# A change to a kernel

A Trainium2 kernel in raw Bass. Each change is traced through the code before it is run; then its result is given, and at the end why.

## The inputs

From the reference program:

~~~python
D_MODEL = 2048
BATCH = 1
SEQ = 1024
DEPTH = 1
DEC_BATCH = 1
DEC_SEQ = 64
PAST_LEN = 128
CHUNK = 64
D_SSM = D_MODEL // 2
D_ATT = D_MODEL // 2
D_INNER = D_SSM + D_ATT
SSM_GROUP = 16
N_GROUPS = D_SSM // SSM_GROUP
STATE_DIM = 64
HEAD_DIM = 128
N_HEADS = D_ATT // HEAD_DIM
Q_BLOCK = 128
D_PROJ = 2 * D_SSM + 4 * D_ATT + N_HEADS
EPS = 1e-6
F_BIAS_INIT = 3.0
DT_MIN = 0.001
DT_MAX = 0.1
kernel_name = "hymba_s5_fox_streaming_encoder"
~~~

The reference program's inputs, by name, type and shape:

~~~text
x_prompt: float32 [1, 1024, 2048]
x_sample: float32 [1, 64, 2048]
cache_k: float32 [1, 1, 128, 8, 128]
cache_v: float32 [1, 1, 128, 8, 128]
cache_logf: float32 [1, 1, 128, 8]
state_ssm_re: float32 [1, 1, 64, 64]
state_ssm_im: float32 [1, 1, 64, 64]
norm_gain: float32 [1, 2048]
w_in: float32 [1, 2048, 6152]
b_f: float32 [1, 8]
q_norm_gain: float32 [1, 128]
k_norm_gain: float32 [1, 128]
ssm_log_dt: float32 [1, 64]
ssm_a_re: float32 [1, 64, 64]
ssm_a_im: float32 [1, 64, 64]
ssm_b_re: float32 [1, 64, 64, 16]
ssm_b_im: float32 [1, 64, 64, 16]
ssm_c_re: float32 [1, 64, 16, 64]
ssm_c_im: float32 [1, 64, 16, 64]
ssm_d: float32 [1, 64, 16]
w_glu: float32 [1, 1024, 1024]
b_glu: float32 [1, 1024]
ssm_out_norm: float32 [1, 1024]
att_out_norm: float32 [1, 1024]
w_out: float32 [1, 2048, 2048]
~~~

## The kernel

This version passes the check below. Parts that the changes do not touch are left out, as marked.

~~~python
import math
from contextlib import ExitStack
import concourse.bass as bass
import concourse.mybir as mybir
D_MODEL, SEQ, DEC, PAST = 2048, 1024, 64, 128
D_SSM = D_ATT = 1024
NH, HD = 8, 128
NG, GC, NP = 64, 16, 64
D_PROJ = 2 * D_SSM + 4 * D_ATT + NH
EPS = 1e-6
P = 128
TOK = SEQ + DEC
KT = D_MODEL // P
TT = SEQ // P + 1
# ... lines 15 to 20 left out
PIECE = 2
# ... lines 22 to 26 left out
CW = 384
COLS = ((0, CW), (CW, CW), (2 * CW, TOK - 2 * CW))
# ... lines 29 to 31 left out
def build_kernel(nc, x_prompt, x_sample, cache_k, cache_v, cache_logf, state_ssm_re, state_ssm_im,
# ... lines 33 to 40 left out
    V, S, G, T = nc.vector, nc.scalar, nc.gpsimd, nc.tensor
# ... lines 42 to 54 left out
    def pool_of(stack):
        def sb(name, shape, dt=f32):
            return stack.enter_context(nc.sbuf_tensor(name, shape, dt))
# ... lines 58 to 65 left out
        def then(self, ins):
            self.eng.wait_ge(self.sem, self.step(ins))
# ... lines 68 to 80 left out
    ys_s = scratch("ys_s", [D_SSM, TOK])
# ... lines 82 to 85 left out
    with ctx:
        sb = pool_of(ctx)
        ident = sb("ident", [P, P])
        identb = sb("identb", [P, P], bf16)
        maskb = sb("maskb", [P, P], bf16)
        ones = sb("ones", [P, P])
# ... lines 92 to 98 left out
        GB = ctx.enter_context(nc.psum_tensor("GB", [P, 3 * 512], f32))
        TB = ctx.enter_context(nc.psum_tensor("TB", [P, 5 * 512], f32))
        def group(bank, b, p=slice(0, P)):
            return bank[p, 512 * b:512 * b + COLS[b][1]]
        def cols(a, b):
            return a[:, COLS[b][0]:COLS[b][0] + COLS[b][1]]
        def halves(bank, a, p=slice(0, P)):
            return ((bank[p, 0:1024].rearrange("p (b c) -> p b c", b=2)[:, :, 0:CW],
                     a[:, 0:2 * CW].rearrange("p (b c) -> p b c", b=2)), (group(bank, 2, p), cols(a, 2)))
        class Weights:
# ... lines 109 to 118 left out
            def split_hi(self, m, s, loads):
                S.wait_ge(self.w_in[s % RAW], 16 * loads)
                S.wait_ge(self.mm, m + 1)
                S.copy(whi[:, s % SPL], wraw[:, s % RAW]).then_inc(self.hi, 1)
# ... lines 123 to 148 left out
        with ExitStack() as st:
# ... lines 150 to 193 left out
            with nc.Block() as block:
                @block.sync
                def _(sp):
# ... lines 197 to 199 left out
                    sp.dma_start(gain[:], norm_gain[0:1, :].to_broadcast([P, D_MODEL])).then_inc(ld_gain, 16)
# ... lines 201 to 212 left out
                    for i, a in enumerate((ssm_c_re, ssm_c_im)):
                        for q in range(4):
                            for g in range(2):
                                src = a[0].rearrange("(q r g) c p -> q g r c p", q=4, g=2)[q, g]
                                sp.dma_start(cin[:, 4 * i + q, g * NP:(g + 1) * NP],
                                             src).then_inc(ld_c, 16)
# ... lines 219 to 225 left out
                    for m in range(1, TT):
                        if m >= 2:
                            sp.wait_ge(x_t, 4 * (m - 1))
                        src = x_prompt[0, m * P:(m + 1) * P] if m < TT - 1 else x_sample[0]
                        sp.dma_start(xt[0:rows[m], m % 2], src).then_inc(ld_x[m % 2], 16)
                    sp.wait_ge(e["t_ev"], 2)
                    sp.dma_start(logf_prompt[0, 0].rearrange("(m p) h -> p m h", p=P), lt[:, 0:TT - 1]).then_inc(e["out"], 16)
                    sp.dma_start(logf_sample[0, 0], lt[0:DEC, TT - 1]).then_inc(e["out"], 16)
# ... lines 234 to 240 left out
                def _(pool):
# ... lines 242 to 252 left out
                    G.tensor_copy(identb[:], ident[:]).then_inc(ident_done, 1)
                @block.scalar
                def _(act):
                    act.wait_ge(ident_done, 2)
                    o = Order(act, "act_order")
                    def x_square(m):
# ... lines 259 to 267 left out
                        S.activation(ssq[0:n, m, 2:3], ssq[0:n, m, 0:1], ACT.Sqrt).then_inc(sqrt_done, 1)
# ... lines 269 to 294 left out
                def _(pe):
# ... lines 296 to 303 left out
                    def tiles(m):
# ... lines 305 to 339 left out
                    ins.then_inc(e["t_mm"], 1)
                @block.vector
                def _(dve):
# ... lines 343 to 382 left out
                    V.tensor_copy(pin[:, 2].rearrange("r (g p) -> r g p", g=2),
                                  ldt[:].unsqueeze(2).to_broadcast([32, 2, NP])).then_inc(dt_bc, 1)
# ... lines 385 to 491 left out
                    dve.wait_ge(e["t_mm"], 1)
                    V.tensor_copy(lt[:, 0:TT - 1], TB[:, 0:64].rearrange("p (m h) -> p m h", h=NH)).then_inc(e["t_ev"], 1)
                    V.tensor_copy(lt[0:DEC, TT - 1], TB[0:DEC, 64:72]).then_inc(e["t_ev"], 1)
                    V.tensor_copy(lfs[:, 0:PAST], TB[0:NH, 512:512 + PAST]).then_inc(e["cum"], 1)
                    V.tensor_copy(lfs[:, PAST:], fx[:, SEQ:TOK]).then_inc(e["cum"], 1)
                    dve.wait_ge(e["one"], 1)
                    V.tensor_tensor_scan(cum[:, 0:SEQ], one8, fx[:, 0:SEQ], 0.0, ALU.mult, ALU.add).then_inc(e["cum"], 1)
                    dve.wait_ge(e["cum"], 3)
                    V.tensor_tensor_scan(cum[:, SEQ:], one8[:, 0:PAST + DEC], lfs, 0.0, ALU.mult, ALU.add).then_inc(e["cum"], 1)
# ... lines 501 to 516 left out
        with ExitStack() as st:
# ... lines 518 to 565 left out
            with nc.Block() as block:
# ... lines 567 to 589 left out
                def _(act):
# ... lines 591 to 596 left out
                    def take_u(tile, ready, count):
                        act.wait_ge(W.done[0], tile + 1)
                        S.copy(cols(UZ, 0), group(GB, 0)).then_inc(e["ga"], 1)
                        act.wait_ge(W.mm, ready)
                        S.copy(cols(UZ, 2), group(GB, 2)).then_inc(e["ga"], count)
                    def body(j, at, last):
                        for s in range(HP if last else 0, NPC):
                            m = number(j, s)
                            if s == at["first"]:
                                act.wait_ge(e["ls_mm"], j + 1)
                                S.copy(LS[:, 0:4], TB[:, 0:512].rearrange("p (a b) -> p a b", a=4)).then_inc(e["ls_act"], 1)
                            if s == HP - 1:
                                take_u(2 * j + 1, W.multiplied(m), 1)
                            if s == NPC - 1:
# ... lines 611 to 613 left out
                                for b in range(3):
# ... lines 615 to 618 left out
                                    S.activation(cols(zs, b), group(GB, b), ACT.Silu).then_inc(e["ga"], 1)
# ... lines 620 to 661 left out
                            if s == at["y"]:
                                act.wait_ge(e["y_mm"], j + 1)
                                S.copy(Y[:, 0:3], TB[:, 3 * 512:3 * 512 + 3 * SC].rearrange("p (g c) -> p g c", g=3))
                                S.copy(Y[:, 6:8], TB[:, 0:2 * SC].rearrange("p (g c) -> p g c", g=2)).then_inc(e["y_act"], 1)
# ... lines 666 to 671 left out
                            if s == at["z"]:
# ... lines 673 to 680 left out
                                act.dma_start(zg_s[ds(j * P, P), :], U[:, 0:TOK]).then_inc(e["zg_out"], 16)
# ... lines 682 to 702 left out
                def _(dve):
# ... lines 704 to 736 left out
                    def take_u(tile):
                        dve.wait_ge(W.done[1], tile + 1)
                        V.tensor_copy(cols(UZ, 1), group(GB, 1)).then_inc(e["gd"], 1)
# ... lines 740 to 837 left out
                def _(pool):
                    o = Order(pool, "pool_ssm")
                    PO = 32
                    def prepare(j):
# ... lines 842 to 851 left out
                        G.tensor_tensor(GR[:, 1], GT[:, 0], GT[:, 1], ALU.add).then_inc(e["g_ready"], 1)
# ... lines 853 to 872 left out
                    def scan(j):
# ... lines 874 to 877 left out
                        G.tensor_tensor(M2[:, 1], SS[:, 1], th, ALU.mult).then_inc(e["m2_done"], 1)
                        pool.wait_ge(e["scan_done"], 2 * j + 1)
                        G.tensor_tensor(M2[:, 0], M1[:, 0], th, ALU.mult).then_inc(e["p2_done"], 1)
                        pool.wait_ge(e["p1_done"], j + 1)
                        h4 = lambda t, i, g: t[g * NP:(g + 1) * NP, i].rearrange("p (q c) -> p q c", q=4)
                        G.tensor_tensor(H[0:NP, 0::2, 1:HC], h4(SS, 0, 0), h4(M2, 1, 0), ALU.add).then_inc(e["h_pool"], 1)
# ... lines 884 to 892 left out
                def _(pe):
                    pe.wait_ge(e["zero_done"], 3)
                    W.credit("pe")
                    def body(j, at, last):
                        for s in range(HP if last else 0, NPC):
# ... lines 898 to 965 left out
                            if s == at["yt"]:
                                pe.wait_ge(e["y_act"], j + 1)
                                pe.wait_ge(e["y_dve"], j + 1)
                                for g in range(8):
                                    T.transpose(TB[:, 512 + g * P:512 + (g + 1) * P], Y[:, g, 0:NB], ident[:])
                                    ins = T.transpose(TB[0:NBS, 3 * 512 + g * P:3 * 512 + (g + 1) * P], Y[:, g, NB + 1:SC], ident[:])
                                ins.then_inc(e["yt_mm"], 1)
                            if s == at["z"]:
                                pe.wait_ge(e["yt_act"], j + 1)
                                pe.wait_ge(e["yt_dve"], j + 1)
                                for t in range(L):
                                    T.transpose(TB[:, 512 + t * P:512 + (t + 1) * P], UC[:, t * P:(t + 1) * P], ident[:])
                                for t in range(L):
                                    ins = T.transpose(TB[:, t * NBS:(t + 1) * NBS], UCS[0:NBS, t * P:(t + 1) * P],
                                                      ident[0:NBS, 0:NBS])
                                ins.then_inc(e["z_mm"], 1)
                                pe.wait_ge(e["fb_ready"], j + 1)
                                T.transpose(TB[0:16, 4 * 512:4 * 512 + P], FB[:], ident[:]).then_inc(e["fin_mm"], 1)
# ... lines 984 to 989 left out
        SQ, SQA = sb("SQ", [P, TOK]), sb("SQA", [P, TOK])
        with ExitStack() as st:
            sbp = pool_of(st)
            QR, KR, VR, ZR = (sbp(n, [P, TOK]) for n in ("QR", "KR", "VR", "ZR"))
            QN, KN = sbp("QN", [P, TOK]), sbp("KN", [P, TOK])
            VT = sbp("VT", [P, TT, P])
            KO = sbp("KO", [P, TT, P])
            NCB = sbp("NCB", [P, CT])
            PR = sbp("PR", [P, SEQ])
            PT = sbp("PT", [P, SEQ])
# ... lines 1000 to 1005 left out
            names = ("ga", "gd", "sq", "ss_mm", "rt", "qn_r", "qn", "kn", "kpt_mm", "kpt", "s_mm", "nmx", "exp", "pn",
                     "pt_mm", "pt_act", "pt_dve", "o_mm", "y", "v_mm", "v_act", "v_dve", "k_mm", "k_act", "k_dve",
                     "in", "zhi", "zlo", "zs_in", "sig", "y1", "yg", "sqg", "sqs", "ys_out", "k_out", "v_out", "y_out", "ysq", "sqa", "init", "qg", "rr")
            e = {n: sem("att_" + n) for n in names}
            KG = D_SSM // P
            GP = KG // PIECE
            ZH, ZL = XH[:, 0:KG], XL[:, 0:KG]
            YH, YL = XH, XL
            SG, QG, ZG, ZS = QR, KR, VR, KO[:].rearrange("p m d -> p (m d)")[:, 0:TOK]
# ... lines 1015 to 1021 stand in the diff
            NCH = D_MODEL // P
            HPC = KG // PIECE
            NPO = 2 * HPC
            GLU0 = NH * NPC
            OUT0 = GLU0 + KG * GP
# ... lines 1027 to 1033 stand in the diff
                return OUT0 + n * NPO + s
            def out_k(s):
                return KG + PIECE * s if s < HPC else PIECE * (s - HPC)
            def raw(slot):
# ... lines 1038 to 1044 left out
            SS_AT = {9: (0, 4), 20: (1, 7)}
            RT_AT = {9: 0, 20: 1}
            REC = 8
            REC_AT = ((11, 12, 13, 14, 15, 16, 17, 18), (22, 22, 23, 23, 25, 25, 26, 26))
# ... lines 1049 to 1057 stand in the diff
                return ROWS[at.index(s)], at.index(s)
            with nc.Block() as block:
                @block.sync
                def _(sp):
                    with sp.Fori(0, NH) as h:
                        for s in range(NPC):
                            col = h * P + 2 * D_SSM + D_ATT * (s // 8)
                            W.load(sp, h * NPC + s, s, col, PIECE * (s % 8))
                    def glu_piece(s):
                        W.load(sp, GLU0 + s, s, s // GP * P, PIECE * (s % GP), w_glu_v)
# ... lines 1068 to 1070 left out
                    def load_ya(k):
                        sp.wait_ge(W.mm, W.multiplied(GLU0 - NPC // 4 + (KG + k) // PIECE))
                        sp.wait_ge(e["y_out"], 16 * (k + 1))
                        sp.dma_start(raw(XL[:, KG + k]), ya_s[k * P:(k + 1) * P, :]).then_inc(yain[k], 16)
                    def load_ys(k):
                        sp.wait_ge(W.mm, W.multiplied(OUT0 - GP + k // PIECE))
                        sp.wait_ge(e["ys_out"], 16 * (k + 1))
                        sp.dma_start(raw(XL[:, k]), ys_s[k * P:(k + 1) * P, :]).then_inc(ysin[k], 16)
# ... lines 1079 to 1084 left out
                    for s in range(RAW, KG * GP):
                        glu_piece(s)
                        if s - RAW < KG - 1:
                            load_ya(s - RAW)
                    for s in range(NPO):
                        out_load(0, s)
                        if s >= HPC:
                            for k in range(PIECE * (s - HPC), min(PIECE * (s - HPC + 1), KG - 1)):
# ... lines 1093 to 1097 left out
                def _(pool):
                    G.memset(SQA[:], 0.0).then_inc(e["init"], 1)
                    pool.wait_ge(e["init"], 1)
                    def part(h, gemm, att, ha):
                        if att:
                            pool.wait_ge(e["y"], NR * (ha + 1))
                            stand(pool, "pool")
                            if gemm:
                                pool.dma_start(ya_s[ds(ha * P, P), :], ZR[:]).then_inc(e["y_out"], 16)
                            pool.wait_ge(e["ysq"], ha + 1)
                            G.tensor_tensor(SQA[:], SQA[:], (SQ if gemm else QG)[:], ALU.add).then_inc(e["sqa"], 1)
                            pool.wait_ge(e["sqa"], ha + 1)
                        if gemm:
# ... lines 1111 to 1114 left out
                            G.tensor_copy(QN[:], QR[:]).then_inc(e["qn"], 1)
# ... lines 1116 to 1119 left out
                            for dst, src in ((CK[:], cache_k[0, 0]), (CV[:], cache_v[0, 0])):
                                pool.dma_start(dst, src.rearrange("t h d -> t (h d)")[:, ds(h * P, P)]).then_inc(e["in"], 16)
                            pool.dma_start(NCB[:], nc_s[ds(h, 1), :].to_broadcast([P, CT])).then_inc(e["in"], 16)
                            for n, src, po, so in (("v", VT, v_prompt, v_sample), ("k", KO, k_prompt, k_sample)):
# ... lines 1124 to 1126 left out
                                pool.dma_start(po[0, 0].rearrange("(m p) h d -> p m (h d)", p=P)[:, :, ds(h * P, P)],
                                               src[:, 0:TT - 1]).then_inc(e[n + "_out"], 16)
                                pool.dma_start(so[0, 0].rearrange("p h d -> p (h d)")[:, ds(h * P, P)],
                                               src[0:DEC, TT - 1]).then_inc(e[n + "_out"], 16)
                    part(0, True, False, None)
                    with pool.Fori(1, NH) as h:
# ... lines 1133 to 1156 stand in the diff
                        if turn is not None:
                            pool.wait_ge(f[f"o_out{b}"], 32 * turn)
                            stand(pool, "pool")
                        pool.dma_start(XO[b][:, 0:TT - 1], x_prompt[0].rearrange("(m p) n -> p m n", p=P)[:, :, ds(n * P, P)]
# ... lines 1161 to 1166 stand in the diff
                    def store(n, b):
                        pool.wait_ge(f["add"], 2 * n + 2)
                        stand(pool, "pool")
                        pool.dma_start(y_prompt[0].rearrange("(m p) n -> p m n", p=P)[:, :, ds(n * P, P)], XO[b][:, 0:TT - 1]
# ... lines 1171 to 1177 stand in the diff
                    with pool.Fori(0, NCH // 2 - 1) as i:
                        for b in range(2):
                            store(2 * i + b, b)
                            residual(2 * i + b + 2, b, i + 1)
                            join(2 * i + b + 1, 1 - b)
# ... lines 1183 to 1188 left out
                def _(act):
# ... lines 1190 to 1194 left out
                    def square_glu(n):
                        act.wait_ge(e["yg"], n + 1)
                        if n:
                            act.wait_ge(e["sqs"], n)
                        if n == KG - 1:
                            act.wait_ge(e["sqa"], NH)
                        S.activation(QG[:], SG[:], ACT.Square).then_inc(e["sqg"], 1)
                    def split_z(k):
                        act.wait_ge(zin[k], 16)
                        S.copy(ZH[:, k], raw(XL[:, k])).then_inc(e["zhi"], 1)
                    def split_ya(k):
                        if k < KG - 1:
                            act.wait_ge(yain[k], 16)
                            S.activation(YH[:, KG + k], raw(XL[:, KG + k]), ACT.Copy, scale=vec[:, 24 + k:25 + k]).then_inc(f["yahi"], 1)
                        else:
                            act.wait_ge(e["y"], NR * NH)
                            S.activation(YH[:, KG + k], ZR[:], ACT.Copy, scale=vec[:, 24 + k:25 + k]).then_inc(f["yahi"], 1)
                    def split_ys(k):
                        if k < KG - 1:
                            act.wait_ge(ysin[k], 16)
                            S.activation(YH[:, k], raw(XL[:, k]), ACT.Copy, scale=vec[:, 16 + k:17 + k]).then_inc(f["yshi"], 1)
                        else:
                            act.wait_ge(e["yg"], KG)
                            act.wait_ge(W.mm, W.multiplied(OUT0 - 1))
                            S.activation(YH[:, k], SG[:], ACT.Copy, scale=vec[:, 16 + k:17 + k]).then_inc(f["yshi"], 1)
                    def part(h, gemm, att, ha):
                        last = isinstance(h, int) and h == NH - 1
                        for s in range(NPC):
# ... lines 1223 to 1230 stand in the diff
                                    act.wait_ge(e["ys_out"], 16 * n)
                                for b in range(3):
                                    if b < 2:
                                        act.wait_ge(W.done[b], 4 * NH + n + 1)
                                    else:
                                        act.wait_ge(W.mm, W.multiplied(NH * NPC + s))
                                    S.activation(cols(SG, b), group(GB, b), ACT.Sigmoid, bias=vec[:, 8 + n:9 + n]
                                                 ).then_inc(e["sig"], 1)
                                table(ACT.Exp)
                            if gemm and s in (7, 15, 23):
# ... lines 1241 to 1244 left out
                                S.copy(cols(raw, 0), group(GB, 0)).then_inc(e["ga"], 1)
                                act.wait_ge(W.mm, W.multiplied(h * NPC + s))
                                S.copy(cols(raw, 2), group(GB, 2)).then_inc(e["ga"], 1)
                            if gemm and s == NPC - 1:
                                if att:
                                    act.wait_ge(e["y_out"], 16 * h)
                                for b in range(3):
# ... lines 1252 to 1255 left out
                                    S.activation(cols(ZR, b), group(GB, b), ACT.Silu).then_inc(e["ga"], 1)
                            if gemm:
# ... lines 1258 to 1262 left out
                            if gemm and s in RT_AT:
                                w = RT_AT[s]
                                table(ACT.Sqrt)
                                act.wait_ge(e["ss_mm"], 2 * h + w + 1)
                                S.activation(SQ[:, 0:SEQ], TB[:, 0:SEQ], ACT.Sqrt, bias=epsc[:], scale=1.0 / HD)
                                S.activation(SQ[:, SEQ:TOK], TB[:, 4 * 512 + P:4 * 512 + P + DEC], ACT.Sqrt, bias=epsc[:],
                                             scale=1.0 / HD).then_inc(e["rt"], 1)
# ... lines 1270 to 1276 left out
                            if att and s == KPT_AT:
                                act.wait_ge(e["kpt_mm"], ha + 1)
                                S.copy(KPT[:], TB[:, 1024:1024 + PAST]).then_inc(e["kpt"], 1)
                            if att and s in T_AT:
                                i, p = row_at(s, T_AT)
                                act.wait_ge(e["pt_mm"], NR * ha + p + 1)
                                if i < NR - 1:
                                    b = min(i + 1, 4) * P
                                    S.copy(PT[:, 0:b], TB[:, 1024:1024 + b]).then_inc(e["pt_act"], 1)
                                else:
                                    S.copy(PT[:, 0:DEC], TB[:, 1024:1024 + DEC])
                                    S.copy(PT[0:DEC, P:P + DEC], TB[0:DEC, 1024 + P:1024 + P + DEC]).then_inc(e["pt_act"], 1)
                            if gemm and s in SQ_AT:
# ... lines 1290 to 1294 left out
                                elif att:
                                    act.wait_ge(e["kn"], h)
                                    act.wait_ge(e["sqa"], ha)
                                S.activation(SQ[:], raw[:], ACT.Square).then_inc(e["sq"], 1)
                            if att and s == YSQ_AT:
                                act.wait_ge(e["y"], NR * (ha + 1))
                                if gemm:
                                    act.wait_ge(e["kn"], h + 1)
                                else:
                                    act.wait_ge(e["sqs"], KG - 1)
                                S.activation((SQ if gemm else QG)[:], ZR[:], ACT.Square).then_inc(e["ysq"], 1)
                            if gemm and s == KT_AT:
                                act.wait_ge(e["k_mm"], h + 1)
# ... lines 1308 to 1313 stand in the diff
                                square_glu(s // GP - 1)
                            if gemm and s == NPC - 2:
                                table(ACT.Silu)
                            if gemm and s == VT_AT:
                                act.wait_ge(e["v_mm"], h + 1)
                                act.wait_ge(e["v_out"], 32 * h)
                                S.copy(VT[:, 0:4], TB[:, 1024:1536].rearrange("p (m d) -> p m d", m=4))
                                S.copy(VT[0:DEC, TT - 1], TB[0:DEC, 4 * 512:4 * 512 + P]).then_inc(e["v_act"], 1)
# ... lines 1322 to 1325 left out
                        part(h, True, True, h - 1)
                    o.leave(NH - 2)
                    part(NH - 1, True, True, NH - 2)
# ... lines 1329 to 1353 stand in the diff
                    with act.Fori(1, NCH - 1) as n:
                        out_chunk(n)
                    out_chunk(NCH - 1)
                @block.vector
                def _(dve):
# ... lines 1359 to 1364 left out
                    def gate_glu(n):
                        dve.wait_ge(e["sig"], 3 * n + 3)
                        dve.wait_ge(e["zs_in"], 32 * (n + 1))
# ... lines 1368 to 1373 stand in the diff
                    def rest_ya(k):
                        dve.wait_ge(f["yahi"], k + 1)
                        V.scalar_tensor_tensor(YL[:, KG + k], raw(XL[:, KG + k]) if k < KG - 1 else ZR[:], vec[:, 24 + k:25 + k],
                                               YH[:, KG + k].bitcast(f32), ALU.mult, ALU.subtract).then_inc(f["yalo"], 1)
                    def rest_ys(k):
                        dve.wait_ge(f["yshi"], k + 1)
                        V.scalar_tensor_tensor(YL[:, k], raw(XL[:, k]) if k < KG - 1 else SG[:], vec[:, 16 + k:17 + k],
                                               YH[:, k].bitcast(f32), ALU.mult, ALU.subtract).then_inc(f["yslo"], 1)
                    def part(h, gemm, att, ha):
                        last = isinstance(h, int) and h == NH - 1
                        for s in range(NPC):
# ... lines 1385 to 1392 stand in the diff
                                if s == 7 and att:
                                    dve.wait_ge(e["qn"], h)
                                V.tensor_copy(cols(raw, 1), group(GB, 1)).then_inc(e["gd"], 1)
                            if gemm:
                                m = s + SPL
# ... lines 1398 to 1405 stand in the diff
                                dve.wait_ge(e["o_mm"], NR * ha + p + 1)
                                V.tensor_tensor(ZR[:, i * P:i * P + n], TB[:, 4 * 512:4 * 512 + n], ZR[:, i * P:i * P + n],
                                                ALU.mult).then_inc(e["y"], 1)
                            if att and s in S_AT:
                                i, p = row_at(s, S_AT)
                                w, n = keys(i)
                                c = 0 if i < NR - 1 else SEQ
# ... lines 1413 to 1420 left out
                                o.then(V.reciprocal(rrec[0:n], rsum[0:n]))
# ... lines 1422 to 1426 left out
                            for w in range(2):
                                for x, at in enumerate(REC_AT[w]):
                                    if gemm and at == s:
                                        if x == 0:
# ... lines 1431 to 1436 stand in the diff
                                V.scalar_tensor_tensor(KN[:], KR[:], vec[:, 33:34], SQ[:], ALU.mult, ALU.mult).then_inc(e["kn"], 1)
                            if gemm and s == KT_AT:
                                dve.wait_ge(e["k_mm"], h + 1)
                                dve.wait_ge(e["k_out"], 32 * h)
                                V.tensor_copy(KO[:, 4:8], TB[:, 512:1024].rearrange("p (m d) -> p m d", m=4)).then_inc(e["k_dve"], 1)
                            if gemm and s == VT_AT:
# ... lines 1443 to 1449 left out
                    o.leave(NH - 2)
                    part(NH - 1, True, True, NH - 2)
                    part(None, False, True, NH - 1)
# ... lines 1453 to 1480 stand in the diff
                            dve.wait_ge(f["bc"], 6)
                        else:
                            dve.wait_ge(f["ot"], n)
                            stand(dve, "dve")
                        for (src, dst), (_, r) in zip(halves(TB, TM), halves(TB, RB[0])):
                            V.tensor_tensor(dst, src, r, ALU.mult).then_inc(f["es"], 1)
                    def add_residual(n, b, turn):
                        dve.wait_ge(f["t_mm"], n + 1)
                        dve.wait_ge(f[f"x_in{b}"], 32 * turn)
                        stand(dve, "dve")
                        V.tensor_tensor(XO[b][0:DEC, TT - 1], XO[b][0:DEC, TT - 1], TB[0:DEC, 2 * 512:2 * 512 + P],
# ... lines 1492 to 1502 stand in the diff
                            if s == HPC - 1:
                                take_att(n, b)
                            if s == NPO - 1:
# ... lines 1506 to 1513 stand in the diff
                    with dve.Fori(0, NCH // 2 - 1) as i:
                        out_chunk(2 * i + 1, 1, i + 1)
                        out_chunk(2 * i + 2, 0, i + 1)
# ... lines 1517 to 1519 left out
                def _(pe):
                    W.credit("pe")
                    def part(h, gemm, att, ha):
                        for s in range(NPC):
                            if gemm:
# ... lines 1525 to 1534 left out
                            else:
                                def free(b):
                                    if s == 0:
                                        pe.wait_ge(e["ga"], 9 * NH - 2 + b)
                                    else:
                                        pe.wait_ge(e["sig"], s // GP * 3 - 2 + b)
                                if s < GP:
                                    pe.wait_ge(e["zlo"], PIECE * (s + 1))
                                W.multiply(GLU0 + s, s, PIECE * (s % GP), s % GP == 0, s % GP == GP - 1, ZH, ZL,
                                           free=free if s % GP == 0 else None)
                            if gemm and s - 1 in RT_AT:
                                pe.wait_ge(e["rt"], 2 * h + RT_AT[s - 1] + 1)
                            if att and s in O_AT:
# ... lines 1548 to 1558 left out
                                else:
                                    T.matmul(O, CV[:], PT[:, 0:DEC], start=True, stop=False)
                                    ins = T.matmul(O, VT[0:DEC, TT - 1], PT[0:DEC, P:P + DEC], start=False, stop=True)
                                ins.then_inc(e["o_mm"], 1)
                            if att and s in S_AT:
# ... lines 1564 to 1580 left out
                                else:
# ... lines 1582 to 1584 left out
                                    T.matmul(TB[0:DEC, PAST:w], q, KN[:, SEQ:TOK], start=True, stop=False)
                                    ins = T.matmul(TB[0:DEC, PAST:w], identb[0:DEC, 0:DEC], maskb[0:DEC, 0:DEC],
                                                   start=False, stop=True)
                                ins.then_inc(e["s_mm"], 1)
                            if att and s == KPT_AT:
                                pe.wait_ge(e["in"], 48 * (ha + 1))
                                pe.wait_ge(e["pt_act"], NR * ha + sum(t < s for t in T_AT))
                                T.transpose(TB[:, 1024:1024 + PAST], CK[:], ident[:]).then_inc(e["kpt_mm"], 1)
                            if att and s in T_AT:
# ... lines 1594 to 1600 left out
                                if i < NR - 1:
                                    for b in range(i + 1):
                                        ins = T.transpose(TB[:, 1024 + b * P:1024 + (b + 1) * P], PR[:, b * P:(b + 1) * P], ident[:])
                                else:
                                    stand(pe, "pe")
                                    T.transpose(TB[:, 1024:1024 + DEC], PR[0:DEC, 0:PAST], ident[0:DEC, 0:DEC])
                                    ins = T.transpose(TB[0:DEC, 1024 + P:1024 + P + DEC], PR[0:DEC, PAST:w], ident[0:DEC, 0:DEC])
                                ins.then_inc(e["pt_mm"], 1)
                            if gemm and s in SS_AT:
# ... lines 1610 to 1614 left out
                                for c, d, n in ((0, 0, 512), (512, 512, 512), (SEQ, 4 * 512 + P, DEC)):
                                    ins = T.matmul(TB[:, d:d + n], ones[:], SQ[:, c:c + n], start=True, stop=True)
                                ins.then_inc(e["ss_mm"], 1)
                            if gemm and s in (KT_AT, VT_AT):
                                src, base, name = (KN, 0, "k") if s == KT_AT else (VR, 1024, "v")
# ... lines 1620 to 1627 left out
                                for m in range(TT):
                                    n = min(P, TOK - m * P)
                                    d = base + m * P if m < TT - 1 else 4 * 512
                                    ins = T.transpose(TB[0:n, d:d + P], src[:, m * P:m * P + n], ident[:])
# ... lines 1632 to 1636 left out
                    def sums(w):
                        if w:
                            pe.wait_ge(e["sqa"], NH)
                            pe.wait_ge(e["y"], NR * NH)
# ... lines 1641 to 1661 stand in the diff
                        if not isinstance(n, int) or n:
                            pe.wait_ge(f["add"], 2 * n)
                        pe.wait_ge(f["es"], 2 * n + 2)
                        stand(pe, "pe")
                        T.transpose(TB[0:DEC, 2 * 512:2 * 512 + P], OT[b][:, SEQ:TOK], ident[:])
                        for m in range(TT - 1):
                            ins = T.transpose(TB[:, 3 * 512 + m * P:3 * 512 + (m + 1) * P], OT[b][:, m * P:(m + 1) * P], ident[:])
                        ins.then_inc(f["t_mm"], 1)
                    def out_chunk(n, b):
                        first = isinstance(n, int) and n == 0
                        for s in range(NPO):
                            free = None
                            if s == 0:
                                def free(i):
                                    if first:
                                        pe.wait_ge(e["sig"], 3 * KG - 2 + i)
                                    else:
                                        pe.wait_ge(f["ea"], 2 * n - (i < 2))
                                        pe.wait_ge(f["bc"], 6)
# ... lines 1681 to 1687 stand in the diff
                                        if i == 2:
                                            pe.wait_ge(f["add"], 2 * n - 1)
                            if first:
                                if s < HPC:
                                    pe.wait_ge(f["yalo"], PIECE * (s + 1))
                                else:
                                    pe.wait_ge(f["yslo"], PIECE * (s - HPC + 1))
                            W.multiply(out_piece(n, s), s, out_k(s), s % HPC == 0, s % HPC == HPC - 1, free=free,
                                       bank=GB if s < HPC else TB)
                            if first and s in SUM_AT:
                                sums(SUM_AT[s])
                            if first and s in BC_AT:
                                broadcast(BC_AT[s])
                            if not first and s == TR_AT:
# ... lines 1702 to 1712 left out
_OUTS = [("y_prompt", (1, SEQ, D_MODEL)), ("y_sample", (1, DEC, D_MODEL)),
         ("k_prompt", (1, 1, SEQ, NH, HD)), ("v_prompt", (1, 1, SEQ, NH, HD)), ("logf_prompt", (1, 1, SEQ, NH)),
         ("hre_prompt", (1, 1, NG, NP)), ("him_prompt", (1, 1, NG, NP)),
         ("k_sample", (1, 1, DEC, NH, HD)), ("v_sample", (1, 1, DEC, NH, HD)), ("logf_sample", (1, 1, DEC, NH)),
# ... lines 1717 to 1733 left out
~~~

## The check

Each version is built for the chip and then run in the instruction-level simulator with its race detector on. The run must end, and the outputs must be finite and agree with the reference within bounds. A version can fail by a data race, a semaphore race, a deadlock, NaN or inf, wrong values, a read of memory that it has not written, or a refusal by the build. The simulator fills memory that was never written with NaN and refuses most reads of bytes that still belong to an earlier tile.

## Change 1, to the kernel above

~~~diff
--- before.py
+++ after.py
@@ -1015,7 +1015,6 @@
             SQS = SQ
             RB = (SQS, SQA)
             rm = sbp("rm", [P, 4, 2, TT])
-            DG = (QN, KN)
             OT = (VR, KR)
             TM = ZR
             XO = (VT, KO)
@@ -1027,7 +1026,7 @@
             zin = [sem(f"att_zin{k}") for k in range(KG)]
             yain = [sem(f"att_yain{k}") for k in range(KG - 1)]
             ysin = [sem(f"att_ysin{k}") for k in range(KG - 1)]
-            onames = ("yahi", "yalo", "yshi", "yslo", "ss", "ms", "rt", "rr", "dg", "bc_mm", "bc", "ea", "es", "ot", "t_mm", "add",
+            onames = ("yahi", "yalo", "yshi", "yslo", "ss", "ms", "rt", "rr", "rs", "bc_mm", "bc", "ea", "sa", "es", "ot", "t_mm", "add",
                       "x_in0", "x_in1", "o_out0", "o_out1")
             f = {n: sem("out_" + n) for n in onames}
             def out_piece(n, s):
@@ -1049,9 +1048,10 @@
             QN_AT, KN_AT, YSQ_AT, KT_AT, VT_AT = 18, 27, 29, 29, 31
             RW = TOK // REC
             Z_AT = {26: (0, 1), 27: (2, 3), 28: (4, 5), 30: (6, 7)}
-            YA_AT = {1: 0, 4: 1, 6: 2, 9: 3, 11: 4, 14: 5, 17: 6, 29: 7}
-            SUM_AT, SCALE_AT, ROOT_AT, BC_AT = {0: 1, 4: 0}, {4: 0}, {4: 0}, {2: 1, 6: 0}
-            TR_AT = 2
+            YA_AT = {1: 0, 9: 1, 14: 2, 17: 3, 20: 4, 22: 5, 25: 6, 29: 7}
+            YS_AT = {0: (0, 1), 2: (2, 3), 3: (4, 5), 4: (6, 7)}
+            SUM_AT, SCALE_AT, BC_AT = {0: 1, 4: 0}, {1: 1, 5: 0}, {5: 1, 7: 0}
+            TR_AT, BC_AT_ATT = 2, 5
             def keys(i):
                 return (P * (i + 1), P) if i < NR - 1 else (PAST + DEC, DEC)
             def row_at(s, at):
@@ -1133,24 +1133,15 @@
                         part(h, True, True, h - 1)
                     def finish_glu(n):
                         pool.wait_ge(e["yg"], n + 1)
-                        if n < KG - 1:
-                            pool.dma_start(ys_s[n * P:(n + 1) * P, :], SG[:]).then_inc(e["ys_out"], 16)
-                        pool.wait_ge(e["sqg"], n + 1)
-                        if n:
-                            G.tensor_tensor(SQS[:], SQS[:], QG[:], ALU.add).then_inc(e["sqs"], 1)
-                        else:
-                            G.tensor_copy(SQS[:], QG[:]).then_inc(e["sqs"], 1)
-                        pool.wait_ge(e["sqs"], n + 1)
+                        pool.dma_start(ys_s[n * P:(n + 1) * P, :], SG[:]).then_inc(e["ys_out"], 16)
                     for n in range(KG):
                         if n == 0:
                             pool.wait_ge(e["v_mm"], NH)
                             pool.wait_ge(e["k_out"], 32 * NH)
                         else:
-                            pool.wait_ge(e["yg"], n)
+                            finish_glu(n - 1)
                         pool.dma_start(ZG[:], zg_s[n * P:(n + 1) * P, :]).then_inc(e["zs_in"], 16)
                         pool.dma_start(ZS, zs_s[n * P:(n + 1) * P, :]).then_inc(e["zs_in"], 16)
-                        if n:
-                            finish_glu(n - 1)
                     part(None, False, True, NH - 1)
                     pool.wait_ge(e["v_out"], 32 * NH)
                     def residual(n, b, turn):
@@ -1161,6 +1152,8 @@
                                        ).then_inc(f[f"x_in{b}"], 16)
                         pool.dma_start(XO[b][0:DEC, TT - 1], x_sample[0][:, ds(n * P, P)]).then_inc(f[f"x_in{b}"], 16)
                     def join(n, b):
+                        if isinstance(n, int) and n == 0:
+                            pool.wait_ge(f["sa"], 1)
                         pool.wait_ge(f["es"], 2 * n + 2)
                         stand(pool, "pool")
                         G.tensor_tensor(OT[b][:], OT[b][:], TM[:], ALU.add).then_inc(f["ot"], 1)
@@ -1171,7 +1164,7 @@
                                        ).then_inc(f[f"o_out{b}"], 16)
                         pool.dma_start(y_sample[0][:, ds(n * P, P)], XO[b][0:DEC, TT - 1]).then_inc(f[f"o_out{b}"], 16)
                     residual(0, 0, None)
-                    finish_glu(KG - 1)
+                    pool.wait_ge(e["yg"], KG)
                     pool.wait_ge(e["k_out"], 32 * NH)
                     residual(1, 1, None)
                     join(0, 0)
@@ -1223,8 +1216,6 @@
                             if last and s in Z_AT:
                                 for k in Z_AT[s]:
                                     split_z(k)
-                            if not gemm and s in YA_AT:
-                                split_ya(YA_AT[s])
                             if not gemm and s % GP == GP - 1:
                                 n = s // GP
                                 if n:
@@ -1308,6 +1299,8 @@
                                 act.wait_ge(e["k_out"], 32 * h)
                                 S.copy(KO[:, 0:4], TB[:, 0:512].rearrange("p (m d) -> p m d", m=4))
                                 S.copy(KO[0:DEC, TT - 1], TB[0:DEC, 4 * 512:4 * 512 + P]).then_inc(e["k_act"], 1)
+                            if not gemm and s in YA_AT:
+                                split_ya(YA_AT[s])
                             if not gemm and s % GP == GP - 2:
                                 table(ACT.Sigmoid)
                             if not gemm and s % GP == 0 and s:
@@ -1329,25 +1322,24 @@
                     part(None, False, True, NH - 1)
                     def root(w):
                         act.wait_ge(f["ms"], 2 - w)
-                        S.activation(rm[:, 1, w, 0:TT - 1], rm[:, 0, w, 0:TT - 1], ACT.Sqrt)
-                        S.activation(rm[0:DEC, 1, w, TT - 1:TT], rm[0:DEC, 0, w, TT - 1:TT], ACT.Sqrt).then_inc(f["rt"], 1)
+                        S.activation(rm[:, 1, w], rm[:, 0, w], ACT.Sqrt).then_inc(f["rt"], 1)
                     def spread(w):
                         act.wait_ge(f["bc_mm"], 2 - w)
                         for b in range(3):
-                            S.copy(cols(RB[w], b), group((GB, TB)[w], b)).then_inc(f["bc"], 1)
-                    for k in range(KG - 1):
-                        split_ys(k)
-                    root(1)
-                    square_glu(KG - 1)
-                    split_ys(KG - 1)
+                            S.copy(cols(RB[w], b), group(GB, b)).then_inc(f["bc"], 1)
                     def out_chunk(n):
                         first = isinstance(n, int) and n == 0
                         for s in range(NPO):
                             m = out_piece(n, s + SPL)
                             if not (isinstance(n, int) and n == NCH - 1 and s + SPL >= NPO):
                                 W.split_hi(m, s + SPL, (OUT0 + s + SPL) // RAW + n * (NPO // RAW) + 1)
-                            if first and s in ROOT_AT:
-                                root(ROOT_AT[s])
+                            if first and s in YS_AT:
+                                for k in YS_AT[s]:
+                                    split_ys(k)
+                            if first and s in SCALE_AT:
+                                root(SCALE_AT[s])
+                                if SCALE_AT[s]:
+                                    square_glu(KG - 1)
                             if first and s in BC_AT:
                                 spread(BC_AT[s])
                     out_chunk(0)
@@ -1368,6 +1360,14 @@
                         V.tensor_tensor(SG[:], SG[:], ZG[:], ALU.mult).then_inc(e["y1"], 1)
                         dve.wait_ge(e["y1"], n + 1)
                         V.tensor_tensor(SG[:], SG[:], ZS, ALU.mult).then_inc(e["yg"], 1)
+                    def add_squares(n):
+                        dve.wait_ge(e["sqg"], n + 1)
+                        if n:
+                            dve.wait_ge(e["sqs"], n)
+                            V.tensor_tensor(SQS[:], SQS[:], QG[:], ALU.add).then_inc(e["sqs"], 1)
+                        else:
+                            dve.wait_ge(e["sqa"], NH - 1)
+                            V.tensor_copy(SQS[:], QG[:]).then_inc(e["sqs"], 1)
                     def rest_z(k):
                         dve.wait_ge(e["zhi"], k + 1)
                         V.tensor_tensor(ZL[:, k], raw(XL[:, k]), ZH[:, k].bitcast(f32), ALU.subtract).then_inc(e["zlo"], 1)
@@ -1385,8 +1385,8 @@
                             if last and s in Z_AT:
                                 for k in Z_AT[s]:
                                     rest_z(k)
-                            if not gemm and s in YA_AT:
-                                rest_ya(YA_AT[s])
+                            if not gemm and s % GP == 0 and s:
+                                gate_glu(s // GP - 1)
                             if gemm and s in (7, 15, 23):
                                 dve.wait_ge(W.done[1], 4 * h + s // 8 + 1)
                                 raw = {7: QR, 15: KR, 23: VR}[s]
@@ -1398,8 +1398,8 @@
                                 W.split_lo(h * NPC + m, m)
                             else:
                                 W.split_lo(NH * NPC + s + SPL, s + SPL)
-                            if not gemm and s % GP == 0 and s:
-                                gate_glu(s // GP - 1)
+                            if not gemm and s % GP == 1 and s > 1:
+                                add_squares(s // GP - 1)
                             if att and s in O_AT:
                                 i, p = row_at(s, O_AT)
                                 n = keys(i)[1]
@@ -1431,6 +1431,8 @@
                                             dve.wait_ge(e["rt"], 2 * h + w + 1)
                                         a = SQ[:, RW * x:RW * (x + 1)]
                                         o.then(V.reciprocal(a, a))
+                            if not gemm and s in YA_AT:
+                                rest_ya(YA_AT[s])
                             if gemm and s == QN_AT:
                                 V.scalar_tensor_tensor(QR[:], QR[:], qg[:], SQ[:], ALU.mult, ALU.mult).then_inc(e["qn_r"], 1)
                             if gemm and s == KN_AT:
@@ -1453,28 +1455,24 @@
                     def scales(w):
                         dve.wait_ge(f["ss"], 2 - w)
                         sums = TB[:, 4 * 512 + TT * w:4 * 512 + TT * (w + 1)]
-                        tiles = ((slice(0, P), slice(0, TT - 1)), (slice(0, DEC), slice(TT - 1, TT)))
-                        ms, rt, rr, tmp = (lambda p, m, i=i: rm[p, i, w, m] for i in range(4))
-                        for p, m in tiles:
-                            ins = V.tensor_scalar(ms(p, m), sums[p, m], 1.0 / D_SSM, EPS, ALU.mult, ALU.add)
-                        ins.then_inc(f["ms"], 1)
+                        ms, rt, rr, tmp = (rm[:, i, w] for i in range(4))
+                        V.tensor_scalar(ms, sums, 1.0 / D_SSM, EPS, ALU.mult, ALU.add).then_inc(f["ms"], 1)
                         dve.wait_ge(f["rt"], 2 - w)
-                        for p, m in tiles:
-                            o.then(V.reciprocal(rr(p, m), rt(p, m)))
-                            o.then(V.tensor_tensor(tmp(p, m), rr(p, m), rr(p, m), ALU.mult))
-                            o.then(V.scalar_tensor_tensor(tmp(p, m), tmp(p, m), -0.5, ms(p, m), ALU.mult, ALU.mult))
-                            o.then(V.scalar_tensor_tensor(rr(p, m), tmp(p, m), 1.5, rr(p, m), ALU.add, ALU.mult))
-                        V.tensor_tensor(DG[w][:, 0:SEQ].rearrange("p (m t) -> p m t", t=P),
-                                        ident[:].unsqueeze(1).to_broadcast([P, TT - 1, P]),
-                                        rm[:, 2, w, 0:TT - 1].unsqueeze(2).to_broadcast([P, TT - 1, P]), ALU.mult)
-                        V.tensor_scalar(DG[w][0:DEC, SEQ:], ident[0:DEC, 0:DEC], rm[0:DEC, 2, w, TT - 1:TT], None, ALU.mult
-                                        ).then_inc(f["dg"], 1)
+                        o.then(V.reciprocal(rr, rt))
+                        o.then(V.tensor_tensor(tmp, rr, rr, ALU.mult))
+                        o.then(V.scalar_tensor_tensor(tmp, tmp, -0.5, ms, ALU.mult, ALU.mult))
+                        V.scalar_tensor_tensor(rr, tmp, 1.5, rr, ALU.add, ALU.mult).then_inc(f["rs"], 1)
                     def take_att(n, b):
                         dve.wait_ge(W.mm, W.multiplied(out_piece(n, HPC - 1)))
-                        if isinstance(n, int) and n == 0:
-                            dve.wait_ge(f["bc"], 3)
                         for (src, dst), (_, r) in zip(halves(GB, OT[b]), halves(GB, RB[1])):
-                            V.tensor_tensor(dst, src, r, ALU.mult).then_inc(f["ea"], 1)
+                            if isinstance(n, int) and n == 0:
+                                V.tensor_copy(dst, src).then_inc(f["ea"], 1)
+                            else:
+                                V.tensor_tensor(dst, src, r, ALU.mult).then_inc(f["ea"], 1)
+                    def scale_att(b):
+                        dve.wait_ge(f["bc"], 3)
+                        dve.wait_ge(f["ea"], 2)
+                        V.tensor_tensor(OT[b][:], OT[b][:], RB[1][:], ALU.mult).then_inc(f["sa"], 1)
                     def take_ssm(n, b):
                         dve.wait_ge(W.mm, W.multiplied(out_piece(n, NPO - 1)))
                         if isinstance(n, int) and n == 0:
@@ -1492,11 +1490,7 @@
                                         ALU.add).then_inc(f["add"], 1)
                         V.tensor_tensor(XO[b][:, 0:TT - 1], XO[b][:, 0:TT - 1],
                                         TB[:, 3 * 512:5 * 512].rearrange("p (m n) -> p m n", n=P), ALU.add).then_inc(f["add"], 1)
-                    for k in range(KG - 1):
-                        rest_ys(k)
                     gate_glu(KG - 1)
-                    scales(1)
-                    rest_ys(KG - 1)
                     def out_chunk(n, b, turn):
                         first = isinstance(n, int) and n == 0
                         for s in range(NPO):
@@ -1506,8 +1500,15 @@
                                 take_ssm(n, b)
                             if not (isinstance(n, int) and n == NCH - 1 and s + SPL >= NPO):
                                 W.split_lo(out_piece(n, s + SPL), s + SPL)
+                            if first and s in YS_AT:
+                                for k in YS_AT[s]:
+                                    rest_ys(k)
                             if first and s in SCALE_AT:
                                 scales(SCALE_AT[s])
+                                if SCALE_AT[s]:
+                                    add_squares(KG - 1)
+                            if first and s == BC_AT_ATT + 1:
+                                scale_att(b)
                             if not first and s == TR_AT:
                                 add_residual(n - 1, 1 - b, turn)
                     out_chunk(0, 0, 0)
@@ -1641,21 +1642,21 @@
                         else:
                             pe.wait_ge(e["sqs"], KG)
                         for m in range(TT):
-                            n = min(P, TOK - m * P)
-                            ins = T.matmul(TB[0:n, 4 * 512 + TT * w + m:4 * 512 + TT * w + m + 1], RB[w][:, m * P:m * P + n],
+                            c = min(m * P, TOK - P)
+                            ins = T.matmul(TB[:, 4 * 512 + TT * w + m:4 * 512 + TT * w + m + 1], RB[w][:, c:c + P],
                                            ones[:, 0:1], start=True, stop=True)
                         ins.then_inc(f["ss"], 1)
                     def broadcast(w):
-                        pe.wait_ge(f["dg"], 2 - w)
+                        pe.wait_ge(f["rs"], 2 - w)
+                        pe.wait_ge(f["ea"], 2)
                         if w == 0:
-                            pe.wait_ge(f["ea"], 2)
-                        bank = (GB, TB)[w]
-                        for b, (c, n) in enumerate(COLS):
-                            full = min(n, SEQ - c)
-                            ins = T.matmul(bank[:, 512 * b:512 * b + full], ones[:], DG[w][:, c:c + full], start=True, stop=True)
-                            if full < n:
-                                ins = T.matmul(bank[:, 512 * b + full:512 * b + n], ones[0:DEC], DG[w][0:DEC, SEQ:],
-                                               start=True, stop=True)
+                            pe.wait_ge(f["bc"], 3)
+                        for m in range(TT):
+                            p = slice(0, P) if m < TT - 1 else slice(P - DEC, P)
+                            n = min(P, TOK - m * P)
+                            c = 512 * (m // 3) + m % 3 * P
+                            ins = T.matmul(GB[:, c:c + n], rm[p, 2, w, m:m + 1].to_broadcast([n, P]), ident[p, p],
+                                           start=True, stop=True)
                         ins.then_inc(f["bc_mm"], 1)
                     def transposes(n, b):
                         pe.wait_ge(f["ot"], n + 1)
@@ -1681,7 +1682,6 @@
                             elif s == HPC:
                                 def free(i):
                                     if first:
-                                        pe.wait_ge(f["bc"], 3)
                                         pe.wait_ge(e["y"], NR * NH)
                                     else:
                                         pe.wait_ge(f["es"], 2 * n - (i < 2))
~~~

### Trace

1. Diff, in order.
- `DG` is dropped; `f` loses "dg" and gains "rs" and "sa".
- `YA_AT` is respaced, `YS_AT` is new, `ROOT_AT` goes; `SCALE_AT` = {1:1, 5:0}, `BC_AT` = {5:1, 7:0}.
- Pool: `finish_glu` only stores SG; the SQS sums leave Pool; `join(0, 0)` waits `sa`.
- ScalarE: `split_ya` sits later in the step; `root` covers all 128 rows; `spread` reads GB for both w; `split_ys`, `root(1)`, `square_glu(7)` move into the first output chunk.
- VectorE: `add_squares` is new; `gate_glu` moves before `split_lo`; `rest_ya` moves; `scales` is shortened; `take_att` copies at n = 0; `scale_att` is new; `rest_ys` moves into the chunk.
- TensorE: `sums` always has 128 rows; `broadcast` uses a broadcast stationary operand and ident, into GB; the TB `free` loses a `bc` wait.

2. Numbers: KG = 8, PIECE = 2, GP = 4, HPC = 4, NPO = 8, TT = 9, TOK = 1088. The GLU has 32 pieces. The buffers alias: SG = QR, QG = KR, ZG = VR, ZS = KO, SQS = SQ, OT = (VR, KR), TM = ZR.

3. Do the new `sums` and `broadcast` agree on which row holds which token? For m = 8, `c = min(m * P, TOK - P)` = 960, so row i holds token 960+i and rows 64..127 are tokens 1024..1087. `broadcast` takes `slice(P - DEC, P)` = 64..127 for that m. The stationary element [k,i] is r[k] and the moving operand is ident[64:128, 64:128], so out[i,j] = r[64+j]. The column is 512*2 + 2*128 = 1280, width 64, ending at 1344 = 1024+320, the end of `group(GB, 2)`. For m = 3, the column is 512, the start of group 1, which matches COLS. Both operands start at partition 64, a legal row strip by the Trainium skill's TensorE page. Values agree.

4. Is any row of `rm` unwritten? `sums` fills 128 rows of nine columns per w, so `rm[:, i, w]` is fully written for i = 0, then 1 by `root`, then 2 and 3. `root` waits `ms`, VectorE waits `rt`, and each later in-place step goes through `o.then` before the one that increments `rs`. Nothing reads stale data.

5. SQS ownership. `add_squares(0)` overwrites SQ. Could Pool still be reading SQ for head 6? `dve.wait_ge(e["sqa"], NH - 1)` waits for seven sums, so heads 0..6 are finished. KN's read of SQ precedes that through `kn` before the YSQ write. Head 7 puts its square in QG. Closed by that wait.

6. QG ping-pong. `square_glu(n)` runs on ScalarE at s = 4(n+1) and waits `sqs` ≥ n; `add_squares(n)` runs on VectorE at s = 4n+5 and waits `sqg` ≥ n+1. First: s = 4 writes QG, s = 5 copies. Middle: n = 3, s = 16 waits sqs 3, given at s = 13. Last in the part: n = 6, s = 28 and s = 29. Then YSQ at 29 waits `sqs` ≥ 7, and Pool adds QG to SQA. `square_glu(7)` waits `sqa` ≥ 8 and `sqs` ≥ 7. Every reuse of QG has its wait, and VectorE alone increments `sqs`.

7. Does `gate_glu` before `split_lo` block the GLU? At s = 4, `gate_glu(0)` needs `sig` 3, hence piece 3 multiplied; its low part was split SPL steps earlier. ScalarE's sigmoid for n waits `ys_out` 16n; Pool stores n-1 after `yg` n, given at VectorE s = 4n, before s = 4n+3. At s = 7: 16 from store 0, yg 1. No cycle. `finish_glu(n - 1)` also waits `yg` n before ZG and ZS are reloaded, so the removed `yg` wait is still present.

8. `split_ya`/`rest_ya` moved on both engines to after their attention work of the step. Index 7 at s = 29 waits `y` ≥ 72, which YSQ at 29 waits for just before on the same engine. On VectorE the O and S blocks of a step come ahead of `rest_ya`, so it cannot hold them.

9. First output chunk, step by step. ScalarE's `split_hi` at s waits until piece s is multiplied (the credit is in left-out lines; the old schedule uses the same relation). TensorE needs `yslo` 2, 4, 6, 8 at s = 4, 5, 6, 7; the splits occur at s = 0, 2, 3, 4 as (0,1), (2,3), (4,5), (6,7). Each precedes its need. `load_ys` waits on GLU multiplies and `ys_out`, and its sp position now meets a ScalarE that has advanced further, not less.

10. Statistics chain. s = 0: `sums(1)` waits `sqa` 8, `y` 72. s = 1: `scales(1)`, `root(1)`, `square_glu(7)`, `add_squares(7)` gives `sqs` 8. s = 4: `sums(0)` waits that. Could `sums(0)` write TB bank 4 while `scales(1)` reads it? The read completes before `ms`, `root`, `rt`, and only then comes `add_squares(7)`. s = 5: `scales(0)` with `root(0)`, then `spread(1)`; TensorE's `broadcast(1)` needs only `rs` 1 and `ea` 2. VectorE at s = 5 needs `ss` 2 from TensorE s = 4. No ring of waits.

11. GB reuse. Pieces 0..3 finish, `take_att` copies GB to VR and raises `ea` to 2. `broadcast(1)` waits `ea` 2, `spread(1)` raises `bc` to 3; `broadcast(0)` waits `bc` 3; `spread(0)` raises it to 6. Chunk 1's `free` waits `bc` 6, which covers both broadcasts. `take_ssm` at s = 7 waits `bc` 6; ScalarE at s = 7 needs piece 7, multiplied before `broadcast(0)`. The waits hold the bank.

12. TB for the ssm half uses banks 0..2 with `y` ≥ 72 only. Is the dropped `bc` 3 missed? It guarded the old attention broadcast in TB, now in GB; attention's TB reads precede the last `y`. The sums in bank 4 are apart. Each single matmul starts its own group, and the Trainium skill's PSUM page says that start clears written bits, not data, so earlier columns survive.

13. `scale_att` at s = 6 waits `bc` 3 and `ea` 2, multiplies VR in place and raises `sa`. Pool's `join(0, 0)` waits `sa` 1 and `es` 2, so it sees scaled data. VR as ZG was last read by `gate_glu(7)` earlier on VectorE. KR as OT[1] is written in chunk 1, after `add_squares(7)`. KO as XO[1] is loaded after `yg` 8 and `k_out`.

14. RB writes: `spread(1)` overwrites SQA after `sums(1)` read it, ordered by `ss`, `rs`, `bc_mm`; `spread(0)` overwrites SQS after `sums(0)` likewise.

15. Left open: whether the builder takes a zero-step fp32 stationary operand, on which the Trainium skill does not say, and the one extra semaphore. No fault was found. The riskiest new access is `broadcast(0)` rewriting GB, closed by `pe.wait_ge(f["bc"], 3)`. The forecast is a pass.

Verdict before the run: it passes the check (chance of passing: 82 in 100).

### Result

The version passed the check. It also gave the right result on a Trainium2 chip.

## Why change 1 passed

A near version failed with a data race:

~~~text
RaceCondition: Single-core race (core 0)
WRITE(KO) without proper synchronization with prior op WRITE(KO) that updates att_zs_in_1 to 256, but this WRITE only waited on att_zs_in_1 >= 224 since its last clear or decrement (1 increments before that are not counted). Both are SDMA packets (numbered per (queue, engine) ring, over the whole run, in the order their producers registered them): prior is packets on SWDGE queue 0 (qPoolDynamic) engines 0,1,2,3,4,5,6,7,8,9,10,11,12,13,14,15 (#85 on engine 0); current is packets on SWDGE queue 0 (qPoolDynamic) engines 0,1,2,3,4,5,6,7,8,9,10,11,12,13,14,15 (#88 on engine 0): same ring (engine 0) [cut]
[cut]
~~~

From that version to this one:

~~~diff
--- before.py
+++ after.py
@@ -1165,4 +1165,6 @@
                         pool.dma_start(y_sample[0][:, ds(n * P, P)], XO[b][0:DEC, TT - 1]).then_inc(f[f"o_out{b}"], 16)
                     residual(0, 0, None)
+                    pool.wait_ge(e["yg"], KG)
+                    pool.wait_ge(e["k_out"], 32 * NH)
                     residual(1, 1, None)
                     join(0, 0)
~~~

The tightest place is KO, which is `ZS` in the GLU and `XO[1]` in the output part. The last trip (n = 7) starts a DMA into `ZS` on Pool's queue, and `residual(1, 1, None)` starts another into `XO[1]`. With `turn` None, `residual` itself waits for nothing. The change removes `finish_glu(KG - 1)`, which held the `yg` wait, and puts `pool.wait_ge(e["yg"], KG)` in its place. `gate_glu(7)` waits `zs_in` 32 * 8 = 256, multiplies by `ZS`, then raises `yg` to 8. The wait therefore proves both that the load has landed and that VectorE has read KO.

The near version lacks that wait. Pool's last one is then in `finish_glu(6)`, `yg` ≥ 7, which implies only `zs_in` 32 * 7 = 224. The message says exactly this: a prior write of KO bringing the semaphore to 256, the new write having waited for 224. The other line, `k_out` 32 * NH, repeats the wait made at n == 0.

The message supplies the pair. The Trainium skill's DMA page supplies the rule: on the same engine and queue a later DMA's write is not ordered after an earlier DMA's write, so the later needs the earlier's full completion count.

The trace in hindsight. The forecast was right. Step 13 holds the deciding line: "KO as XO[1] is loaded after yg 8 and k_out". It states the wait without the counts 224 and 256, and step 1 does not list the `yg` wait that replaces `finish_glu(KG - 1)`. Step 15 calls `broadcast(0)` into GB the riskiest access; its guard holds too, but the near run points to KO. Step 9 rests on left-out credit lines, and the 72 in steps 8, 10 and 12 on an NR whose definition is left out. The pass settles step 15's doubts: the build took the broadcast stationary operand and the net one extra semaphore, and the chip run gave the right result.

To carry over. When a helper call that also carried a wait is removed before a buffer is reloaded by DMA, check that a remaining wait proves the last earlier DMA into that buffer complete, since the same queue does not order the two.
